# A change to a kernel

A Trainium2 kernel in Tile. Each change is traced through the code before it is run; then its result is given, and at the end why.

## The inputs

From the reference program:

~~~python
D_MODEL = 1024
BATCH = 1
SEQ = 512
DEPTH = 2
CHUNK = 64
RET_HEADS = 4
RET_DK = 128
RET_DV = 256
RET_QK = RET_HEADS * RET_DK
RET_V = RET_HEADS * RET_DV
ROPE_BASE = 10000.0
HG_HEADS = 8
HG_DK = 128
HG_DV = 128
HG_K = HG_HEADS * HG_DK
HG_V = HG_HEADS * HG_DV
HG_BLOCK = 16
SWA_HQ = 16
SWA_HKV = 4
SWA_HD = 64
SWA_Q = SWA_HQ * SWA_HD
SWA_KV = SWA_HKV * SWA_HD
SWA_WINDOW = 128
SWA_WIN_CHUNKS = SWA_WINDOW // CHUNK
D_FF = 2816
N_EXPERTS = 8
TOP_K = 2
D_EXP = 3584
N_DENSE = (DEPTH + 1) // 2
N_MOE = DEPTH // 2
LN_EPS = 1e-5
RMS_EPS = 1e-6
DN_ALPHA = (2.0 * DEPTH) ** 0.25
DN_BETA = (8.0 * DEPTH) ** -0.25
IN_SPLITS = (RET_QK, RET_QK, RET_V, RET_V,
             HG_K, HG_K, HG_V, HG_V,
             SWA_Q, SWA_KV, SWA_KV,
             D_MODEL, D_MODEL, D_MODEL)
N_IN = sum(IN_SPLITS)
kernel_name = "hybrid_retention_hgrn2_swa_moe_deepnorm"
_drawn_inputs = setup_inputs
def setup_inputs(seed: int = 0) -> dict:
    key = jax.random.key(seed)
    ks = jax.random.split(key, 24)
    f32 = jnp.float32
    D = D_MODEL
    def nrm(k, shape, scale):
        return jax.random.normal(k, shape, f32) * scale
    return {
        'x': nrm(ks[0], (BATCH, SEQ, D), 1.0),
        'ln_in_g': 1.0 + nrm(ks[1], (D,), 0.02),
        'ln_in_b': nrm(ks[2], (D,), 0.02),
        'w_in': nrm(ks[3], (DEPTH, D, N_IN), D ** -0.5),
        'ret_w_out': nrm(ks[4], (DEPTH, RET_V, D), DN_BETA * RET_V ** -0.5),
        'hgrn_lower_bounds': 1.0 + nrm(ks[5], (DEPTH, HG_K), 0.5),
        'hgrn_norm_g': 1.0 + nrm(ks[6], (DEPTH, HG_DV), 0.02),
        'hgrn_w_out': nrm(ks[7], (DEPTH, HG_V, D), DN_BETA * HG_V ** -0.5),
        'swa_sinks': nrm(ks[8], (DEPTH, SWA_HQ), 0.5),
        'swa_w_out': nrm(ks[9], (DEPTH, SWA_Q, D), DN_BETA * SWA_Q ** -0.5),
        'w_o': nrm(ks[10], (DEPTH, D, D), DN_BETA * D ** -0.5),
        'ln_mix_g': 1.0 + nrm(ks[11], (DEPTH, D), 0.02),
        'ln_mix_b': nrm(ks[12], (DEPTH, D), 0.02),
        'ffn_w_gate': nrm(ks[13], (N_DENSE, D, D_FF), D ** -0.5),
        'ffn_w_up': nrm(ks[14], (N_DENSE, D, D_FF), D ** -0.5),
        'ffn_w_down': nrm(ks[15], (N_DENSE, D_FF, D), DN_BETA * D_FF ** -0.5),
        'moe_router': nrm(ks[16], (N_MOE, D, N_EXPERTS), D ** -0.5),
        'moe_w_gate': nrm(ks[17], (N_MOE, N_EXPERTS, D, D_EXP), D ** -0.5),
        'moe_w_up': nrm(ks[18], (N_MOE, N_EXPERTS, D, D_EXP), D ** -0.5),
        'moe_w_down': nrm(ks[19], (N_MOE, N_EXPERTS, D_EXP, D), DN_BETA * D_EXP ** -0.5),
        'ln_ffn_g': 1.0 + nrm(ks[20], (DEPTH, D), 0.02),
        'ln_ffn_b': nrm(ks[21], (DEPTH, D), 0.02),
    }
def setup_inputs(seed=0):
    import zlib
    import numpy as np
    out = dict(_drawn_inputs(seed))
    spreads = {}
    factors = {'hgrn_norm_g': 8.0, 'swa_sinks': 8.0}
    for name, (base, spread) in spreads.items():
        noise = np.random.default_rng([zlib.crc32(name.encode()), seed]).standard_normal(out[name].shape)
        drawn = base * np.exp(spread * noise) if base else spread * noise
        out[name] = __import__('jax').numpy.asarray(drawn.astype(out[name].dtype))
    for name, factor in factors.items():
        out[name] = (out[name] * factor).astype(out[name].dtype)
    return out
~~~

## The kernel

This version passes the check below. Parts that the changes do not touch are left out, as marked.

~~~python
import math
from contextlib import ExitStack
import numpy as np
import concourse.bass as bass
import concourse.tile as tile
from concourse import mybir
F32 = mybir.dt.float32
FR = mybir.dt.float32r
BF = mybir.dt.bfloat16
F16 = mybir.dt.float16
I32 = mybir.dt.int32
U8 = mybir.dt.uint8
# ... lines 13 to 15 left out
PSUM = bass.MemoryType.PSUM
DRAM = bass.MemoryType.DRAM
P = 128
D = 1024
S = 512
NJ = S // P
KD = D // P
DEPTH = 2
RH, RDK, RDV = 4, 128, 256
HH = 8
HQ, HKV, HD = 16, 4, 64
GQ = HQ // HKV
DFF = 2816
KF = DFF // P
NE = 8
DEXP = 3584
KE = DEXP // P
LN_EPS = 1e-5
RMS_EPS = 1e-6
ALPHA = (2.0 * DEPTH) ** 0.25
# ... lines 36 to 41 stand in the diff
OFF = np.concatenate([[0], np.cumsum(SPLITS)]).tolist()
RQ, RK, RV, RG, HGQ, HGF, HGI, HGG, SQ, SK, SV, GA, GB, GC = range(14)
def swa_heads():
    return [(gp, i, par) for gp in range(HKV // 2) for i in range(GQ) for par in range(2)]
def col_chunk(w, cols):
    k = w.shape[0] // P
    return w[:, cols].reshape(k, P, len(cols)).transpose(1, 0, 2).reshape(P, -1)
def wide_chunks(w, cols, per):
    k = w.shape[0] // P
    t = w[:, cols].reshape(k // per, per, P, len(cols)).transpose(0, 2, 1, 3)
    return [t[i].reshape(P, -1) for i in range(k // per)]
def r_(a, n):
    return list(range(a, a + n))
def layer_stream(w_in, ret, hg, swa, w_o):
    def cols(part, a, n=128):
        return col_chunk(w_in, r_(OFF[part] + a, n))
    def wide(part, a):
        return wide_chunks(w_in, r_(OFF[part] + a, 512), 2)
    def gated(gate, wy):
        g = [cols(gate, 128 * d) for d in range(KD)]
        y = [col_chunk(wy, r_(128 * d, 128)) for d in range(KD)]
        o = g[:GATE_AHEAD]
        for d in range(KD):
            o.append(y[d])
            o += g[d + GATE_AHEAD:d + GATE_AHEAD + 1]
        return o
    def head(h):
        return [cols(HGF, 128 * h), cols(HGQ, 128 * h)]
    def ret_head(h):
        return [cols(RQ, 128 * h), cols(RK, 128 * h)]
    rows = []
    for gp, i, par in swa_heads():
        rows += r_(64 * ((2 * gp + par) * GQ + i), 64)
    out = wide(HGI, 0)
# ... lines 76 to 86 stand in the diff
        out += wide_chunks(w_o, r_(512 * half, 512), 2)
    return np.ascontiguousarray(np.stack(out))
def ffn_stream(wg, wu, wd):
    out = []
    for f in range(KF):
        out.append(col_chunk(wg, r_(128 * f, 128)))
        out.append(col_chunk(wu, r_(128 * f, 128)))
    for half in range(2):
        out += wide_chunks(wd, r_(512 * half, 512), 2)
    return np.ascontiguousarray(np.stack(out))
def moe_gu(wg, wu):
    a = wg.reshape(NE, KD, P, KE, P)
    b = wu.reshape(NE, KD, P, KE, P)
    t = np.stack([a, b], 0)
    return np.ascontiguousarray(t.transpose(1, 4, 0, 3, 2, 5)).reshape(NE, KE, 2, P, KD * P)
def moe_down(wd):
    t = wd.reshape(NE, 4, 7, P, KD, P)
    return np.ascontiguousarray(t.transpose(0, 4, 1, 3, 2, 5)).reshape(NE, KD, 4, P, 7 * P)
def constants():
    c = {}
    c["ident"] = np.eye(P, dtype=np.float32)
    half = RDK // 2
    inv = (1.0 / (np.float32(10000.0) ** np.linspace(0.0, 1.0, half, dtype=np.float32))).astype(np.float32)
    ang = np.arange(S, dtype=np.float32)[None, :] * inv[:, None]
    cs, sn = np.cos(ang).astype(np.float32), np.sin(ang).astype(np.float32)
    c["rot"] = np.stack([np.concatenate([cs, cs], 0), np.concatenate([-sn, sn], 0)], 1)
    t = np.arange(S)[None, :] - np.arange(P)[:, None]
    dec = []
    for h in range(RH):
        lg = math.log(1.0 - 2.0 ** (-5.0 - h))
        dec.append(np.where(t >= 0, np.exp(np.maximum(t, 0) * lg) * RDK ** -0.5, 0.0))
    c["decay"] = np.ascontiguousarray(np.stack(dec, 1)).astype(np.float32)
# ... lines 119 to 126 left out
    c["iota"] = np.ascontiguousarray(np.broadcast_to(np.arange(CAP, dtype=np.float32)[None, :], (P, CAP)))
    e = np.arange(NE, dtype=np.float32)
# ... lines 129 to 132 left out
    c["tok"] = tk
    return c
class Stream:
    def __init__(self, nc, pool, ahead, raws, parts, half):
        self.nc, self.pool, self.ahead, self.raws, self.parts, self.half = nc, pool, ahead, raws, parts, half
# ... lines 138 to 140 left out
    def _prep(self):
        nc = self.nc
        ap = self.todo.pop(0)
        n = ap.shape[-1]
        raw = self.pool.tile([P, 1024], F32, name="raw", bufs=self.raws)
        nc.sync.dma_start(raw[:, :n], ap)
        hi = self.pool.tile([P, 1024], FR, name="whi", bufs=self.parts)
        lo = self.pool.tile([P, 1024], F16 if self.half else FR, name="wlo", bufs=self.parts)
        if self.half:
            nc.scalar.activation(hi[:, :n], raw[:, :n], AF.Copy, scale=WS)
            nc.vector.scalar_tensor_tensor(lo[:, :n], raw[:, :n], WS, hi[:, :n].bitcast(F32),
                                           op0=OP.mult, op1=OP.subtract)
        else:
            nc.scalar.activation(hi[:, :n], raw[:, :n], AF.Copy)
            nc.vector.tensor_tensor(lo[:, :n], raw[:, :n], hi[:, :n].bitcast(F32), OP.subtract)
        self.ready.append((hi, lo))
    def fill(self, n=None):
        while self.todo and len(self.ready) < (n or self.ahead):
            self._prep()
    def take(self, n=1):
        self.fill(n)
        r = [self.ready.pop(0) for _ in range(n)]
# ... lines 163 to 166 left out
def body(tc, A, out, dbg=None):
    nc = tc.nc
    es = ExitStack()
    const = es.enter_context(tc.tile_pool(name="const", bufs=1))
    es_h = ExitStack()
    spool = es_h.enter_context(tc.tile_pool(name="stream", bufs=1))
    hpool = es_h.enter_context(tc.tile_pool(name="hT", bufs=1))
    psM = es.enter_context(tc.tile_pool(name="psM", bufs=4, space=PSUM))
# ... lines 175 to 181 stand in the diff
    def load_const(name, shape, dt=F32):
        t = const.tile(shape, dt, name=name)
        G.dma_start(t, A[name])
# ... lines 185 to 190 stand in the diff
    V.memset(eps_ln, LN_EPS)
    eps_rms = const.tile([P, 1], F32, name="eps_rms")
    V.memset(eps_rms, RMS_EPS)
    zero1 = const.tile([P, 1], F32, name="zero1")
    V.memset(zero1, 0.0)
    def split_evac(ps, hi, lo, src_f32=None):
        SC.activation(hi, ps, AF.Copy)
        V.tensor_tensor(lo, ps, hi.bitcast(F32), OP.subtract)
    def mm3(ps, whi, wlo, xhi, xlo, first, last):
        T.matmul(ps, whi, xhi, start=first, stop=False)
        T.matmul(ps, whi, xlo, start=False, stop=False)
        T.matmul(ps, wlo, xhi, start=False, stop=last)
    hbuf = []
    def ln_tile(pool, j, r, gb, bb, hT, to_out):
        st = pool.tile([P, 2, 6], F32, name="ln_st", bufs=2)
        for q in range(2):
            V.bn_stats(st[:, q], r[:, 512 * q:512 * q + 512])
        mv = pool.tile([P, 4], F32, name="ln_mv", bufs=2)
        V.bn_aggr(mv[:, 0:2], st)
# ... lines 210 to 213 left out
        if to_out is not None:
            SY.dma_start(to_out[j * P:(j + 1) * P], r)
            return
        SC.dma_start(hbuf[0][j * P:(j + 1) * P], r)
        for kk in range(2):
            tp = psM.tile([P, 4, P], F32, name="mx")
            for k in range(4):
                T.transpose(tp[:, k], r[:, (4 * kk + k) * P:(4 * kk + k + 1) * P], ident)
            split_evac(tp, hT[0][:, 4 * kk:4 * kk + 4, j * P:(j + 1) * P],
                       hT[1][:, 4 * kk:4 * kk + 4, j * P:(j + 1) * P])
    def new_hT():
        hi = hpool.tile([P, KD, S], FR, name="hThi")
        lo = hpool.tile([P, KD, S], FR, name="hTlo")
        return hi, lo
    def new_hbuf(n):
        hb = dram.tile([S, D], F32, name=f"hspill{n}")
        hbuf[:] = [hb]
    def proj_f(hT, kn=KD):
        whi, wlo = stream.next()
        ps = psA.tile([P, S], F32, name="acc")
# ... lines 234 to 239 stand in the diff
        pss = []
        for i in range(n):
            ps = psA.tile([P, S], F32, name="acc")
            pss.append(ps)
        for th in range(2):
            tk = slice(256 * th, 256 * th + 256)
            for ps, (whi, wlo) in zip(pss, ws):
                for k in range(KD):
                    sl = slice(k * P, (k + 1) * P)
                    mm3(ps[:, tk], whi[:, sl], wlo[:, sl], hT[0][:, k, tk], hT[1][:, k, tk], k == 0, k == KD - 1)
        return pss
    def proj_t(xT, kn, per, n):
        pss = []
        for j in range(NJ):
            ps = psA.tile([P, n], F32, name="acc")
            pss.append(ps)
        def tile_(j, k, w, q):
            tj = slice(j * P, (j + 1) * P)
            sl = slice(q * n, (q + 1) * n)
            T.matmul(pss[j], xT[0][:, k, tj], w[0][:, sl], start=(k == 0), stop=False)
            T.matmul(pss[j], xT[0][:, k, tj], w[1][:, sl], start=False, stop=False)
            T.matmul(pss[j], xT[1][:, k, tj], w[0][:, sl], start=False, stop=(k == kn - 1))
        nch = kn // per
        last = min(4, nch)
        for c in range(nch - last):
            w = stream.next()
# ... lines 266 to 276 stand in the diff
        SC.dma_start(gb, rows(g_ap))
        bb = pool.tile([P, D], F32, name="ln_b", bufs=1)
        SC.dma_start(bb, rows(b_ap))
        old = hbuf[0]
        rs = []
        for j in range(NJ):
            r = pool.tile([P, D], F32, name="ln_r", bufs=4)
            SC.dma_start(r, old[j * P:(j + 1) * P])
            rs.append(r)
        new_hbuf(nxt)
        for half in range(2):
            pss = proj_t(xT, kn, per, 512)
            for j in range(NJ):
                sl = slice(512 * half, 512 * half + 512)
                V.scalar_tensor_tensor(rs[j][:, sl], rs[j][:, sl], ALPHA, pss[j], op0=OP.mult, op1=OP.add)
        hT = new_hT()
        for j in range(NJ):
            ln_tile(pool, j, rs[j], gb, bb, hT, None)
            if after is not None:
                after(j, hT)
        return hT
    def add_stream(name, n):
        stream.add([A[name][i] for i in range(n)])
    add_stream("w_l0", A["w_l0"].shape[0])
    add_stream("w_ffn", A["w_ffn"].shape[0])
    add_stream("w_l1", A["w_l1"].shape[0])
    hT = new_hT()
    new_hbuf("in")
    with tc.tile_pool(name="ln0", bufs=1) as pool:
        rs = []
        for j in range(NJ):
            r = pool.tile([P, D], F32, name="ln_r", bufs=4)
            SY.dma_start(r, A["x"][j * P:(j + 1) * P])
            rs.append(r)
            if j == 0:
                gb = pool.tile([P, D], F32, name="ln_g", bufs=1)
                SY.dma_start(gb, rows(A["ln_in_g"]))
                bb = pool.tile([P, D], F32, name="ln_b", bufs=1)
                SY.dma_start(bb, rows(A["ln_in_b"]))
# ... lines 316 to 319 left out
    with tc.tile_pool(name="cm", bufs=1) as pool:
        cm = pool.tile([P, NJ, P], F32, name="cm")
        G.dma_start(cm, A["cmask"])
# ... lines 323 to 325 left out
    G.dma_start(hng, A["hgrn_norm_g"].rearrange("l d -> (l d)")[None, :].broadcast_to([P, DEPTH * P])
                .rearrange("p (l d) -> p l d", l=DEPTH))
    sinks = const.tile([P, DEPTH, 2, 2, GQ], F32, name="sinks")
    G.dma_start(sinks.rearrange("p l a b i -> p (l a b i)"), rows(A["sinks"]))
    lbt = const.tile([P, DEPTH, HH], F32, name="lbt")
    G.dma_start(lbt, A["lower"])
    lbs = const.tile([P, 6, HH], F32, name="lbs")
    ad = []
    for i in range(2):
        t = const.tile([P, NJ, P], F32, name=f"adiag{i}")
        V.memset(t, 0.0)
        ad.append(t)
# ... lines 338 to 349 left out
    rt = const.tile([P, KD, 2, NE], FR, name="rt")
    tri = const.tile([P, P], BF, name="tri")
    tok = const.tile([P, NJ, 2], BF, name="tokb")
    with tc.tile_pool(name="rtr", bufs=1) as pool:
        raw = pool.tile([P, KD, NE], F32, name="rraw")
        G.dma_start(raw, A["router"])
        SC.activation(rt[:, :, 0], raw, AF.Copy)
        V.tensor_tensor(rt[:, :, 1], raw, rt[:, :, 0].bitcast(F32), OP.subtract)
        tri32 = pool.tile([P, P], F32, name="tri32")
        G.dma_start(tri32, A["tri"])
        V.tensor_copy(tri, tri32)
        tok32 = pool.tile([P, NJ, 2], F32, name="tok32")
        G.dma_start(tok32, A["tok"])
        V.tensor_copy(tok, tok32)
# ... lines 364 to 367 left out
    def gated_norm(pool, o_j, n, gate_j, width):
        ss = pool.tile([P, 2, NJ], F32, name="ss", bufs=2)
        scr = pool.tile([P, width], F32, name="scr", bufs=1)
        for j in range(n):
            SC.activation(scr, o_j[j], AF.Square, accum_out=ss[:, 0, j:j + 1])
        SC.activation(ss[:, 1, :n], ss[:, 0, :n], AF.Sqrt, bias=eps_rms, scale=1.0 / width)
        V.reciprocal(ss[:, 1, :n], ss[:, 1, :n])
        for j in range(n):
            V.scalar_tensor_tensor(gate_j[j], o_j[j], ss[:, 1, j:j + 1], gate_j[j], op0=OP.mult, op1=OP.mult)
    def to_branch(gate, c0, br, k):
        tp = psM.tile([P, NJ, P], F32, name="mx")
        for j in range(NJ):
            T.transpose(tp[:, j], gate[:, j, c0:c0 + P], ident)
# ... lines 381 to 387 stand in the diff
    def ret_qk(pool, hT, rot):
        qk = []
        for which in range(2):
            ps = proj_f(hT)
            sw = pool.tile([P, S], F32, name="sw", bufs=2)
            SC.activation(sw[0:64], ps[64:128], AF.Copy)
            SC.activation(sw[64:128], ps[0:64], AF.Copy)
            t = pool.tile([P, S], F32, name="rqk", bufs=4)
            V.tensor_tensor(t, ps, rot[:, 0], OP.mult)
            G.tensor_tensor(sw, sw, rot[:, 1], OP.mult)
            G.tensor_tensor(t, t, sw, OP.add)
            qk.append(t)
        return qk
    def ret_head(pool, h, qk, v, g, decay):
        hh = h % 2
        q, k = qk
        pt = []
        for i in range(NJ):
            n = S - i * P
            ps = psM.tile([P, S], F32, name="mx")
            T.matmul(ps[:, :n], k[:, i * P:(i + 1) * P], q[:, i * P:], start=True, stop=True)
# ... lines 409 to 423 stand in the diff
        k = pool.tile([P, S], F32, name="hk", bufs=2)
        SC.activation(f, ps, AF.Sigmoid)
        SC.activation(k, ps, AF.Sigmoid, scale=-1.0)
        if layer > 0:
            V.tensor_scalar(f, f, lbs[:, 4, h:h + 1], lbs[:, 3, h:h + 1], op0=OP.mult, op1=OP.add)
            V.tensor_scalar(k, k, lbs[:, 4, h:h + 1], None, op0=OP.mult)
        ps = proj_f(hT)
        q = pool.tile([P, S], F32, name="hq", bufs=3)
# ... lines 432 to 438 stand in the diff
            return t.rearrange("p (b two h) -> p b two h", two=2, h=hw)
        def double(hw):
            nb = S // (2 * hw)
            cv, ev = bl(c, hw), bl(e, hw)
            G.tensor_tensor(ev[:, :, 0], ev[:, :, 0],
                            cv[:, :, 1, hw - 1:hw].broadcast_to([P, nb, hw]), OP.mult)
# ... lines 445 to 447 left out
        SC.activation(e1[:, :, 0], c1[:, :, 1], AF.Copy)
        G.memset(e1[:, :, 1], 1.0)
# ... lines 450 to 457 left out
        qd = pool.tile([P, S], F32, name="hqd", bufs=2)
        kd = pool.tile([P, S], F32, name="hkd", bufs=2)
        qdv, kdv = bl(qd, 16), bl(kd, 16)
        V.tensor_tensor(qdv[:, :, 0], qv[:, :, 0], rv[:, :, 0], OP.mult)
        V.tensor_tensor(qdv[:, :, 1], qv[:, :, 1], cv[:, :, 1], OP.mult)
        G.tensor_tensor(kdv[:, :, 0], kv[:, :, 0], ev[:, :, 0], OP.mult)
        V.tensor_tensor(kdv[:, :, 1], kv[:, :, 1], rv[:, :, 1], OP.mult)
        ql, kl = {}, {}
        for hw in (32, 64, 128, 256):
            double(hw // 2)
            nb = S // (2 * hw)
            ql[hw] = pool.tile([P, nb, hw], F32, name=f"ql{hw}", bufs=2)
# ... lines 470 to 475 stand in the diff
            T.matmul(pd[:, j], kd[:, j * P:(j + 1) * P], qd[:, j * P:(j + 1) * P], start=True, stop=True)
        V.copy_predicated(a, cmask, pd)
        pl = psM.tile([P, 2, NJ, 64], F32, name="mx")
        for j in range(NJ):
            T.matmul(pl[0:64, 0, j], kl[32][:, 2 * j:2 * j + 2].rearrange("p a b -> p (a b)"),
                     ql[32][:, 2 * j:2 * j + 2].rearrange("p a b -> p (a b)"), start=True, stop=True)
            T.matmul(pl[0:64, 1, j], kl[64][:, j], ql[64][:, j], start=True, stop=True)
        SC.activation(a[0:32, :, 32:64], pl[0:32, 0, :, 0:32], AF.Copy)
        SC.activation(a[64:96, :, 96:128], pl[32:64, 0, :, 32:64], AF.Copy)
        SC.activation(a[0:64, :, 64:128], pl[0:64, 1], AF.Copy)
        px = psM.tile([P, 2, 256], F32, name="mx")
        for i in range(2):
            T.matmul(px[:, i], kl[256][:, 0, i * P:(i + 1) * P], ql[256][:, 0], start=True, stop=True)
        ax = pool.tile([P, 2, 256], F32, name="ax", bufs=1)
        SC.activation(ax, px, AF.Copy)
        py = psM.tile([P, 2, P], F32, name="mx")
        for i in range(2):
# ... lines 493 to 498 stand in the diff
            if j % 2:
                terms.append((ay[:, j // 2], j - 1))
            if j >= 2:
                terms += [(ax[:, i, (j - 2) * P:(j - 1) * P], i) for i in range(2)]
            for n, (l, i) in enumerate(terms):
                T.matmul(po[:, j], l, v[:, i, hh * P:(hh + 1) * P], start=(n == 0), stop=(n == len(terms) - 1))
        gated_norm(pool, [po[:, j] for j in range(NJ)], NJ, [g[:, j, hh * P:(hh + 1) * P] for j in range(NJ)], P)
    def hgrn_gate(tok, layer, hT):
        g = token_major(tok, "tokg", hT, AF.Silu)
        for j in range(NJ):
# ... lines 509 to 539 stand in the diff
        khi, klo = [], []
        lo_, hi_ = slice(0, 64), slice(64, 128)
        for c in range(2):
            ps = proj_f(hT)
            for rp in (lo_, hi_):
                kh = pool.tile([P, S], FR, name="skh", bufs=4)
                kl = pool.tile([P, S], FR, name="skl", bufs=4)
                for dst in (lo_, hi_):
                    SC.activation(kh[dst], ps[rp], AF.Copy)
                for dst in (lo_, hi_):
                    V.tensor_tensor(kl[dst], ps[rp], kh[rp].bitcast(F32), OP.subtract)
                khi.append(kh)
                klo.append(kl)
        v = pool.tile([P, NJ, 256], F32, name="sv", bufs=1)
        for j, ps in enumerate(proj_t(hT, KD, 4, 256)):
            SC.activation(v[:, j], ps, AF.Copy)
# ... lines 556 to 562 stand in the diff
                for i2 in range(2):
                    qj = q[:, 2 * ii + i2, j * P:(j + 1) * P]
                    T.matmul(ps[:, i2, w0:], qj, khi[g][:, kw], start=True, stop=False)
# ... lines 566 to 572 stand in the diff
            V.tensor_scalar(st[:, 1], st[:, 0], -1.0, None, op0=OP.mult)
            V.tensor_tensor(st[:, 2], sk, st[:, 0], OP.subtract)
            SC.activation(st[:, 2], st[:, 2], AF.Exp)
            for i in range(GQ):
                SC.activation(s[:, i, w0:], s[:, i, w0:], AF.Exp, bias=st[:, 1, i:i + 1], scale=HD ** -0.5,
                              accum_out=st[:, 3, i:i + 1])
            V.tensor_tensor(st[:, 3], st[:, 3], st[:, 2], OP.add)
# ... lines 580 to 603 stand in the diff
                ps = proj_f(hT)
                for i, own, oth in ((2 * a, lo_, hi_), (2 * a + 1, hi_, lo_)):
# ... lines 606 to 625 stand in the diff
            if first:
                V.tensor_tensor(mg[d], ps, sg, OP.mult)
            else:
                V.tensor_tensor(sg, ps, sg, OP.mult)
                if fin is None:
                    G.tensor_tensor(mg[d], mg[d], sg, OP.add)
                else:
                    G.tensor_tensor(sg, mg[d], sg, OP.add)
                    SC.activation(fin[0][:, d], sg, AF.Copy)
                    V.tensor_tensor(fin[1][:, d], sg, fin[0][:, d].bitcast(F32), OP.subtract)
            if d + GATE_AHEAD < KD:
                gate()
    def pair(pool, name):
        hi = pool.tile([P, KD, S], FR, name=name + "hi", bufs=1)
        lo = pool.tile([P, KD, S], FR, name=name + "lo", bufs=1)
        return hi, lo
    def mixers(layer, hT, g_ap, b_ap, after=None):
        def pool_(name, side=None, waits="tile"):
            es_ = ExitStack()
            return es_, es_.enter_context(tc.tile_pool(name=name, bufs=1, reuse_waits=waits, side=side))
        e_bp, bp = pool_("mixb")
        e_tok, tok = pool_("tok", "right")
        v0 = token_major(tok, "tokv", hT, AF.Copy)
# ... lines 649 to 658 stand in the diff
        for d in range(KD):
# ... lines 660 to 685 stand in the diff
        e_ln, pool = pool_("lnp")
# ... lines 687 to 692 stand in the diff
            hi = pool.tile([P, KF, S], FR, name="hidhi")
            lo = pool.tile([P, KF, S], FR, name="hidlo")
            with tc.tile_pool(name="lnf", bufs=1, reuse_waits="tile") as lp:
                first = proj_f_halves(hT, 4)
                for f in range(KF):
                    pg = first.pop(0) if first else proj_f(hT)
                    t = lp.tile([P, S], F32, name="fg", bufs=2)
                    SC.activation(t, pg, AF.Silu)
                    pu = first.pop(0) if first else proj_f(hT)
                    V.tensor_tensor(t, pu, t, OP.mult)
                    SC.activation(hi[:, f], t, AF.Copy)
                    V.tensor_tensor(lo[:, f], t, hi[:, f].bitcast(F32), OP.subtract)
                return out_ln(lp, (hi, lo), KF, 2, g_ap, b_ap, "f")
    def overflow(pool, e, hT, ovd, acc):
        ow = pool.tile([P, NJ], F32, name="ow")
        SY.dma_start(ow, ovd[bass.ds(e, 1)].rearrange("o p j -> (o p) j"))
        def weight(ap, n):
            raw = pool.tile([P, 1024], F32, name="oraw")
            SY.dma_start(raw[:, :n], ap.rearrange("o p c -> (o p) c"))
            hi = pool.tile([P, 1024], FR, name="ohi")
            SC.activation(hi[:, :n], raw[:, :n], AF.Copy)
            lo = pool.tile([P, 1024], FR, name="olo")
            V.tensor_tensor(lo[:, :n], raw[:, :n], hi[:, :n].bitcast(F32), OP.subtract)
            return hi, lo
        half = KE // 4
        for part in range(4):
            hhi = pool.tile([P, half, S], FR, name="ohhi")
            hlo = pool.tile([P, half, S], FR, name="ohlo")
            for f in range(half):
                pss = []
                for q in range(2):
                    hi, lo = weight(A["w_gu"][bass.ds(e, 1), half * part + f, q], KD * P)
                    ps = psA.tile([P, S], F32, name="acc")
                    for k in range(KD):
                        sl = slice(k * P, (k + 1) * P)
                        mm3(ps, hi[:, sl], lo[:, sl], hT[0][:, k], hT[1][:, k], k == 0, k == KD - 1)
                    pss.append(ps)
                t = pool.tile([P, S], F32, name="ot")
                SC.activation(t, pss[0], AF.Silu)
                V.tensor_tensor(t, pss[1], t, OP.mult)
                SC.activation(hhi[:, f], t, AF.Copy)
                V.tensor_tensor(hlo[:, f], t, hhi[:, f].bitcast(F32), OP.subtract)
            for d in range(KD):
                ps = psA.tile([P, S], F32, name="acc")
                hi, lo = weight(A["w_dn"][bass.ds(e, 1), d, part], half * P)
                for f in range(half):
                    sl = slice(f * P, (f + 1) * P)
                    mm3(ps, hi[:, sl], lo[:, sl], hhi[:, f], hlo[:, f], f == 0, f == half - 1)
                t = pool.tile([P, S], F32, name="ot")
                SC.activation(t, ps, AF.Copy)
                tp = psM.tile([P, NJ, P], F32, name="mx")
                for j in range(NJ):
                    T.transpose(tp[:, j], t[:, j * P:(j + 1) * P], ident)
# ... lines 746 to 749 left out
    def route(j, hT):
        if j == 0:
            t = psM.tile([P, NJ, NE], F32, name="mx")
            route_ps.append(t)
        pl = route_ps[0][:, j]
        tj = slice(j * P, (j + 1) * P)
        for k in range(KD):
            mm3(pl, hT[0][:, k, tj], hT[1][:, k, tj], rt[:, k, 0], rt[:, k, 1], k == 0, k == KD - 1)
    def moe(hT, g_ap, b_ap):
        with tc.tile_pool(name="route", bufs=1, side="right") as mp, ExitStack() as psg_:
# ... lines 760 to 762 left out
            SC.activation(lg, route_ps[0], AF.Copy)
            dump("logits", lg)
# ... lines 765 to 783 left out
            pr = psM.tile([P, NJ, NE], F32, name="mx")
            for j in range(NJ):
                for i in range(j + 1):
                    T.matmul(pr[:, j], tri if i == j else ones, selb[:, i], start=(i == 0), stop=(i == j))
            rank = mp.tile([P, NJ, NE], F32, name="rank")
            SC.activation(rank, pr, AF.Copy)
            def gather(e):
                xg = mp.tile([P, KD, 2, CAP], FR, name="xg", bufs=2)
                xh = mp.tile([P, KD, CAP], F16, name="xh", bufs=2)
# ... lines 793 to 796 left out
                for b0, bn in blocks:
                    pi = psM.tile([P, 2], F32, name="mx")
                    for j in range(NJ):
                        T.matmul(pi[:bn], o1[:, j, b0:b0 + bn], tok[:, j], start=(j == 0), stop=(j == NJ - 1))
# ... lines 801 to 805 left out
                    G.indirect_dma_start(out=xt[:bn], out_offset=None, in_=hsrc[:, :],
                                         in_offset=bass.IndirectOffsetOnAxis(ap=ix[:bn, :1], axis=0))
                    for kk in range(2):
                        tp = psM.tile([P, 4, P], F32, name="mx")
                        for k in range(4):
                            T.transpose(tp[:, k, :bn], xt[:bn, (4 * kk + k) * P:(4 * kk + k + 1) * P],
                                        ident[:bn, :bn])
                        x0 = xg[:, 4 * kk:4 * kk + 4, 0, b0:b0 + bn]
                        SC.activation(x0, tp[:, :, :bn], AF.Copy, scale=XS)
                        V.scalar_tensor_tensor(xg[:, 4 * kk:4 * kk + 4, 1, b0:b0 + bn], tp[:, :, :bn], XS,
                                               x0.bitcast(F32), op0=OP.mult, op1=OP.subtract)
                        G.tensor_copy(xh[:, 4 * kk:4 * kk + 4, b0:b0 + bn],
# ... lines 818 to 820 left out
            dump("xg", xg[0][:, :, 0].bitcast(F32))
# ... lines 822 to 851 left out
            pc = psM.tile([P, NE], F32, name="mx")
            for j in range(NJ):
                T.matmul(pc, ones, selb[:, j], start=(j == 0), stop=(j == NJ - 1))
# ... lines 855 to 867 left out
            for j in range(NJ):
                SC.dma_start(acc[:, j], hsrc[j * P:(j + 1) * P])
                SC.activation(acc[:, j], acc[:, j], AF.Copy, scale=ALPHA)
            n_more = nc.values_load(nxi[0:1, 0:1], min_val=0, max_val=NE,
                                    skip_runtime_bounds_check_because="a comparison times the number of experts")
            with tc.tile_pool(name="over", bufs=1) as op_:
# ... lines 874 to 877 left out
            es_acc.close()
            es_h.close()
            e_st = ExitStack()
            stream = Stream(nc, e_st.enter_context(tc.tile_pool(name="stream2", bufs=1)), 3, 6, 4, True)
            for e in range(NE):
                stream.add([A["w_gu"][e, f, q] for f in range(KE) for q in range(2)])
                stream.add([A["w_dn"][e, d, c] for d in range(KD) for c in range(4)])
            stream.fill()
            psG = psg_.enter_context(tc.tile_pool(name="psG", bufs=2, space=PSUM))
            bp_ = ExitStack()
            bp = bp_.enter_context(tc.tile_pool(name="experts", bufs=1, reuse_waits="tile"))
            def flat(ps):
                return ps[:, :2 * CAP].rearrange("p (a c) -> p a c", a=2)
            def accumulate(jobs, n):
                for ps, w, x, first, last in jobs:
                    for k in range(n):
                        T.matmul(ps, w[0][:, k * P:(k + 1) * P], x(k)[0], start=(first and k == 0), stop=False)
                for ps, w, x, first, last in jobs:
                    for k in range(n):
                        T.matmul(ps[:, 0], w[1][:, k * P:(k + 1) * P], x(k)[1], start=False,
                                 stop=(last and k == n - 1))
            def expert(e, xs, nxt):
                xg, xh = xs
                hid = []
                for f in range(KE):
                    ps = psG.tile([P, 2, 512], F32, name="gu", bufs=2)
                    ws = stream.take(2)
                    accumulate([(flat(ps[:, q]), ws[q], lambda k: (xg[:, k], xh[:, k]), True, True)
                                for q in range(2)], KD)
                    t = bp.tile([P, 2, CAP], F32, name="gt", bufs=2)
                    SC.activation(t, ps[:, :, CAP:2 * CAP], AF.Copy)
                    V.tensor_tensor(t, ps[:, :, :CAP], t, OP.add)
                    s = bp.tile([P, CAP], F32, name="gs", bufs=2)
                    SC.activation(s, t[:, 0], AF.Silu, scale=1.0 / (WS * XS))
                    G.tensor_tensor(s, s, t[:, 1], OP.mult)
                    hd = bp.tile([P, 2, CAP], FR, name="hd", bufs=KE + 6)
                    SC.activation(hd[:, 0], s, AF.Copy, scale=1.0 / WS)
                    V.scalar_tensor_tensor(hd[:, 1], s, 1.0 / WS, hd[:, 0].bitcast(F32),
                                           op0=OP.mult, op1=OP.subtract)
                    hh = bp.tile([P, CAP], F16, name="hh", bufs=KE + 6)
                    G.tensor_copy(hh, hd[:, 0].bitcast(F32))
                    hid.append((hd, hh))
                    if f == KE // 2 and nxt is not None:
                        nxt.append(gather(e + 1))
                yt = bp.tile([P, KD, CAP], F32, name="yt", bufs=1)
                for d in range(KD):
                    ps = psM.tile([P, 512], F32, name="mx")
# ... lines 925 to 929 left out
                    SC.activation(yt[:, d], pv[:, 1], AF.Copy, scale=1.0 / (WS * XS))
                    V.scalar_tensor_tensor(yt[:, d], pv[:, 0], 1.0 / (WS * XS), yt[:, d], op0=OP.mult, op1=OP.add)
                for b0, bn in blocks:
                    ys = bp.tile([P, D], F32, name="ys", bufs=2)
                    for kk in range(2):
                        tp = psM.tile([P, 4, P], F32, name="mx")
                        for k in range(4):
                            T.transpose(tp[:bn, k], yt[:, 4 * kk + k, b0:b0 + bn], ident)
# ... lines 938 to 968 left out
    hT = mixers(0, hT, A["ln_mix_g"][0], A["ln_mix_b"][0])
    dump("hT_m0", hT[0].bitcast(F32))
    if stages >= 2:
        hT = dense_ffn(hT, A["ln_ffn_g"][0], A["ln_ffn_b"][0])
        dump("hT_f0", hT[0].bitcast(F32))
    if stages >= 3:
        hT = mixers(1, hT, A["ln_mix_g"][1], A["ln_mix_b"][1], route if stages >= 4 else None)
# ... lines 976 to 1010 left out
~~~

## The check

Each version is built for the chip and then run in the instruction-level simulator with its race detector on. The run must end, and the outputs must be finite and agree with the reference within bounds. A version can fail by a data race, a semaphore race, a deadlock, NaN or inf, wrong values, a read of memory that it has not written, or a refusal by the build. The simulator fills memory that was never written with NaN and refuses most reads of bytes that still belong to an earlier tile. Tile gives a tile its slot at its first write; tiles of one tag take their slots in the order in which the code first writes them, while other ready work may be reordered; a deadlock over slots is found when the kernel is built.

## Change 1, to the kernel above

~~~diff
--- before.py
+++ after.py
@@ -36,6 +36,7 @@
 CAP = 160
 NEG = -1e30
 GATE_AHEAD = 2
+LAT_H = 13.0
 WS = 4096.0
 XS = 1.0 / 64.0
 SPLITS = (512, 512, 1024, 1024, 1024, 1024, 1024, 1024, 1024, 256, 256, 1024, 1024, 1024)
@@ -76,11 +77,13 @@
     out += [cols(SK, 128 * c) for c in range(2)]
     out += wide_chunks(w_in, r_(OFF[SV], 256), 4)
     out += [cols(SQ, 128 * c) for c in range(8)]
-    out += head(0) + wide(HGG, 0) + head(1) + head(2) + wide(HGI, 512) + head(3)
-    out += head(4) + wide(HGG, 512) + head(5) + head(6) + head(7)
-    out += gated(GC, swa[rows])
+    out += wide(HGG, 0) + head(0) + head(1) + wide(HGI, 512)
+    out += head(2) + head(3) + wide(HGG, 512)
+    for h in range(4, HH):
+        out += head(h)
+    out += wide(RV, 0) + gated(GC, swa[rows])
     for half in range(2):
-        out += wide(RV, 512 * half) + ret_head(2 * half) + wide(RG, 512 * half) + ret_head(2 * half + 1)
+        out += (wide(RV, 512) if half else []) + ret_head(2 * half) + wide(RG, 512 * half) + ret_head(2 * half + 1)
     out += gated(GB, hg)
     out += gated(GA, ret)
     for half in range(2):
@@ -175,7 +178,7 @@
     dram = es.enter_context(tc.tile_pool(name="dram", bufs=1, space=DRAM))
     es_acc = ExitStack()
     psA = es_acc.enter_context(tc.tile_pool(name="psA", bufs=4, space=PSUM))
-    V, SC, G, T, SY = nc.vector, nc.scalar, nc.gpsimd, nc.tensor, nc.sync
+    V, SC, G, SY = nc.vector, nc.scalar, nc.gpsimd, nc.sync
     def dump(name, ap):
         if dbg is not None and name in dbg:
             G.dma_start(dbg[name], ap)
@@ -185,6 +188,50 @@
         return t
     ident = load_const("ident", [P, P])
     stream = Stream(nc, spool, 2, 3, 4, False)
+    es.enter_context(tc.manual_schedule(engines={mybir.EngineType.PE}))
+    class PE:
+        clock = 0.0
+        @classmethod
+        def matmul(cls, out_, lhsT, rhs, start, stop):
+            n = 1
+            for d in rhs.shape[1:]:
+                n *= d
+            t = n / 2400.0
+            if rhs.dtype == F32:
+                t *= 4
+            elif rhs.dtype == FR:
+                t = max(t, 0.107)
+            cls.clock += max(t, 0.03)
+            nc.tensor.matmul(out_, lhsT, rhs, start=start, stop=stop)
+        @classmethod
+        def transpose(cls, out_, in_, idn):
+            cls.clock += 0.107
+            nc.tensor.transpose(out_, in_, idn)
+    T = PE
+    later = []
+    flushing = []
+    def soon(after, fn, *a):
+        task = (PE.clock + after, fn, a)
+        if flushing:
+            later.insert(1, task)
+        else:
+            later.append(task)
+    def tick(budget=4.0):
+        end = PE.clock + budget
+        while PE.clock < end:
+            due = [t for t in later if t[0] <= PE.clock]
+            if not due:
+                return
+            task = max(due, key=lambda t: getattr(t[1], "prio", 0))
+            later.remove(task)
+            task[1](*task[2])
+    def flush():
+        later.sort(key=lambda t: -getattr(t[1], "prio", 0))
+        flushing.append(1)
+        while later:
+            _, fn, a = later.pop(0)
+            fn(*a)
+        flushing.clear()
     def rows(ap):
         return ap[None, :].broadcast_to([P, ap.shape[-1]])
     eps_ln = const.tile([P, 1], F32, name="eps_ln")
@@ -234,6 +281,7 @@
         for k in range(kn):
             sl = slice(k * P, (k + 1) * P)
             mm3(ps, whi[:, sl], wlo[:, sl], hT[0][:, k], hT[1][:, k], k == 0, k == kn - 1)
+        tick()
         return ps
     def proj_f_halves(hT, n):
         ws = stream.take(n)
@@ -266,11 +314,13 @@
             for j in range(NJ):
                 for q in range(per):
                     tile_(j, c * per + q, w, q)
+            tick()
         ws = stream.take(last)
         for j in range(NJ):
             for i, w in enumerate(ws):
                 for q in range(per):
                     tile_(j, (nch - last + i) * per + q, w, q)
+            tick()
         return pss
     def out_ln(pool, xT, kn, per, g_ap, b_ap, nxt, after=None):
         gb = pool.tile([P, D], F32, name="ln_g", bufs=1)
@@ -381,7 +431,7 @@
         tf = tp.rearrange("p a b -> p (a b)")
         split_evac(tf, br[0][:, k], br[1][:, k])
     def token_major(tok, name, hT, func):
-        t = tok.tile([P, NJ, 512], F32, name=name, bufs=2)
+        t = tok.tile([P, NJ, 512], F32, name=name)
         for j, ps in enumerate(proj_t(hT, KD, 2, 512)):
             SC.activation(t[:, j], ps, func)
         return t
@@ -409,15 +459,17 @@
             p = pool.tile([P, n], F32, name=f"rp{i}", bufs=1)
             V.tensor_tensor(p, ps[:, :n], decay[:, h, :n], OP.mult)
             pt.append(p)
-        os_ = []
-        for jj in range(2):
-            ps = psM.tile([P, 2, RDV], F32, name="mx")
-            for j in (2 * jj, 2 * jj + 1):
-                for i in range(j + 1):
-                    T.matmul(ps[:, j % 2], pt[i][:, (j - i) * P:(j - i + 1) * P],
-                             v[:, i, hh * RDV:(hh + 1) * RDV], start=(i == 0), stop=(i == j))
-                os_.append(ps[:, j % 2])
-        gated_norm(pool, os_, NJ, [g[:, j, hh * RDV:(hh + 1) * RDV] for j in range(NJ)], RDV)
+        def values():
+            os_ = []
+            for jj in range(2):
+                ps = psM.tile([P, 2, RDV], F32, name="mx")
+                for j in (2 * jj, 2 * jj + 1):
+                    for i in range(j + 1):
+                        T.matmul(ps[:, j % 2], pt[i][:, (j - i) * P:(j - i + 1) * P],
+                                 v[:, i, hh * RDV:(hh + 1) * RDV], start=(i == 0), stop=(i == j))
+                    os_.append(ps[:, j % 2])
+            gated_norm(pool, os_, NJ, [g[:, j, hh * RDV:(hh + 1) * RDV] for j in range(NJ)], RDV)
+        soon(3.5, values)
     def hgrn_in(pool, layer, h, hT):
         ps = proj_f(hT)
         f = pool.tile([P, S], F32, name="hf", bufs=3)
@@ -432,7 +484,6 @@
         SC.activation(q, ps, AF.Copy)
         return f, k, q
     def hgrn_head(pool, h, fkq, v, g):
-        hh = h % 4
         c, k, q = fkq
         e = pool.tile([P, S], F32, name="he", bufs=2)
         def bl(t, hw):
@@ -470,6 +521,9 @@
             kl[hw] = pool.tile([P, nb, hw], F32, name=f"kl{hw}", bufs=2)
             V.tensor_tensor(ql[hw], bl(q, hw)[:, :, 1], bl(c, hw)[:, :, 1], OP.mult)
             G.tensor_tensor(kl[hw], bl(k, hw)[:, :, 0], bl(e, hw)[:, :, 0], OP.mult)
+        soon(LAT_H, hgrn_scores, pool, h, qd, kd, ql, kl, v, g)
+    def hgrn_scores(pool, h, qd, kd, ql, kl, v, g):
+        hh = h % 4
         a = ad[h % 2]
         pd = psM.tile([P, NJ, P], F32, name="mx")
         for j in range(NJ):
@@ -493,6 +547,8 @@
             T.matmul(py[:, i], kl[128][:, i], ql[128][:, i], start=True, stop=True)
         ay = pool.tile([P, 2, P], F32, name="ay", bufs=1)
         SC.activation(ay, py, AF.Copy)
+        soon(2.5, hgrn_values, pool, hh, a, ax, ay, v, g)
+    def hgrn_values(pool, hh, a, ax, ay, v, g):
         po = psM.tile([P, NJ, P], F32, name="mx")
         for j in range(NJ):
             terms = [(a[:, j], j)]
@@ -509,31 +565,26 @@
             gv = g[:, j].rearrange("p (a d) -> p a d", a=4)
             G.tensor_tensor(gv, gv, hng[:, layer:layer + 1].broadcast_to([P, 4, P]), OP.mult)
         return g
-    def hgrn(pool, tok, layer, hT, v0):
-        vs, gs = [v0, None], [None, None]
-        def finish(h, x):
-            hgrn_head(pool, h, x, vs[h // 4], gs[h // 4])
+    def hgrn(pool, tok, layer, hT, v0, g0):
+        vs, gs = [v0, None], [g0, None]
         if layer > 0:
             lower_bounds()
-        for grp in range(2):
-            x = hgrn_in(pool, layer, 4 * grp, hT)
-            gs[grp] = hgrn_gate(tok, layer, hT)
-            finish(4 * grp, x)
-            for i in (1, 2):
-                finish(4 * grp + i, hgrn_in(pool, layer, 4 * grp + i, hT))
-            if grp == 0:
+        for h in range(HH):
+            if h == 2:
                 vs[1] = token_major(tok, "tokv", hT, AF.Copy)
-            finish(4 * grp + 3, hgrn_in(pool, layer, 4 * grp + 3, hT))
+            if h == HH // 2:
+                gs[1] = hgrn_gate(tok, layer, hT)
+            hgrn_head(pool, h, hgrn_in(pool, layer, h, hT), vs[h // 4], gs[h // 4])
         return gs
-    def retention(pool, tok, hT, rot, decay):
+    def retention(pool, tok, hT, rot, decay, v0):
         gs = []
         for half in range(2):
-            v = token_major(tok, "tokv", hT, AF.Copy)
+            v = token_major(tok[1], "tokv", hT, AF.Copy) if half else v0
             qk = ret_qk(pool, hT, rot)
-            g = token_major(tok, "tokg", hT, AF.Silu)
-            ret_head(pool, 2 * half, qk, v, g, decay)
+            g = token_major(tok[half], "tokg", hT, AF.Silu)
+            soon(0.0, ret_head, pool, 2 * half, qk, v, g, decay)
             qk = ret_qk(pool, hT, rot)
-            ret_head(pool, 2 * half + 1, qk, v, g, decay)
+            soon(4.5, ret_head, pool, 2 * half + 1, qk, v, g, decay)
             gs.append(g)
         return gs
     def swa(pool, layer, hT, br):
@@ -556,7 +607,7 @@
         def scores(g, j, q):
             w0 = P if j == 0 else 0
             nw = 256 - w0
-            s = pool.tile([P, GQ, 256], F32, name="ssb", bufs=3)
+            s = pool.tile([P, GQ, 256], F32, name="ssb", bufs=5)
             kw = slice((j - 1) * P + w0, (j + 1) * P)
             for ii in range(2):
                 ps = psM.tile([P, 2, 256], F32, name="mx")
@@ -566,7 +617,7 @@
                     T.matmul(ps[:, i2, w0:], qj, klo[g][:, kw], start=False, stop=True)
                 V.tensor_tensor(s[:, 2 * ii:2 * ii + 2, w0:], ps[:, :, w0:],
                                 wmask[:, None, w0:].broadcast_to([P, 2, nw]), OP.add)
-            st = pool.tile([P, 4, GQ], F32, name="sst", bufs=5)
+            st = pool.tile([P, 4, GQ], F32, name="sst", bufs=6)
             sk = sinks[:, layer, g // 2, g % 2]
             V.tensor_reduce(st[:, 0], s[:, :, w0:], AX.X, OP.max)
             V.scalar_tensor_tensor(st[:, 0], st[:, 0], HD ** -0.5, sk, op0=OP.mult, op1=OP.max)
@@ -580,24 +631,28 @@
             V.reciprocal(st[:, 3], st[:, 3])
             G.tensor_tensor(s[:, :, w0:], s[:, :, w0:], st[:, 3, :, None].broadcast_to([P, GQ, nw]), OP.mult)
             return s
-        def values(g, j, s):
-            gp, par = divmod(g, 2)
-            rp = slice(64 * par, 64 * par + 64)
+        def turn(g, j, s):
             us = [1] if j == 0 else [0, 1]
             pts = []
             for u in us:
                 tp = psM.tile([P, GQ, P], F32, name="mx")
                 for i in range(GQ):
                     T.transpose(tp[:, i], s[:, i, u * P:(u + 1) * P], ident)
-                pt = pool.tile([P, GQ, P], F32, name="spt", bufs=2)
+                pt = pool.tile([P, GQ, P], F32, name="spt", bufs=4)
                 SC.activation(pt, tp, AF.Copy)
-                pts.append(pt)
+                pts.append((u, pt))
+            soon(1.5, values, g, j, pts)
+        def values(g, j, pts):
+            gp, par = divmod(g, 2)
+            rp = slice(64 * par, 64 * par + 64)
             po = psM.tile([P, GQ, P], F32, name="mx")
-            for u, pt in zip(us, pts):
-                T.matmul(po[rp], v[:, j - 1 + u, 64 * g:64 * g + 64], pt, start=(u == us[0]), stop=(u == 1))
+            for u, pt in pts:
+                T.matmul(po[rp], v[:, j - 1 + u, 64 * g:64 * g + 64], pt, start=(u == pts[0][0]), stop=(u == 1))
             split_evac(po[rp], br[0][rp, gp * GQ:(gp + 1) * GQ, j * P:(j + 1) * P],
                        br[1][rp, gp * GQ:(gp + 1) * GQ, j * P:(j + 1) * P])
-        units = []
+        values.prio = 1
+        def unit(g, j, q):
+            soon(8.0, turn, g, j, scores(g, j, q))
         for g in range(HKV):
             q = pool.tile([P, GQ, S], FR, name="sqt", bufs=2)
             for a in range(2):
@@ -606,20 +661,19 @@
                     SC.activation(q[own, i], ps[own], AF.Copy)
                     V.tensor_tensor(q[oth, i], ps[own], q[own, i].bitcast(F32), OP.subtract)
             for j in range(NJ):
-                units.append((g, j, scores(g, j, q)))
-                if len(units) > 2:
-                    values(*units.pop(0))
-        while units:
-            values(*units.pop(0))
-    def gate_merge(pool, hT, br, mg, first, fin):
+                soon(1.5, unit, g, j, q)
+    def gate_merge(pool, hT, br, mg, first, fin, tasks=()):
         sgs = []
         def gate():
             ps = proj_f(hT)
             sg = pool.tile([P, S], F32, name="sg", bufs=GATE_AHEAD + 1)
             SC.activation(sg, ps, AF.Sigmoid)
             sgs.append(sg)
-        for _ in range(GATE_AHEAD):
+        tasks = list(tasks)
+        for i in range(GATE_AHEAD):
             gate()
+            for _ in range((len(tasks) + GATE_AHEAD - 1 - i) // (GATE_AHEAD - i)):
+                tasks.pop(0)()
         for d in range(KD):
             ps = proj_f(br)
             sg = sgs[d]
@@ -649,10 +703,14 @@
         e_swa, pool = pool_("swa")
         br = pair(bp, "br")
         swa(pool, layer, hT, br)
-        dump(f"swa{layer}", br[0].bitcast(F32))
+        g0 = hgrn_gate(tok, layer, hT)
+        flush()
         e_swa.close()
         e_hgr, pool = pool_("hgr")
-        gs = hgrn(pool, tok, layer, hT, v0)
+        e_tok2, tok2 = pool_("tok2", "right")
+        gs = hgrn(pool, tok2, layer, hT, v0, g0)
+        rv0 = token_major(tok, "tokv", hT, AF.Copy)
+        flush()
         e_hgr.close()
         e_mg, mgp = pool_("mgp")
         mg = []
@@ -660,26 +718,26 @@
             t = mgp.tile([P, S], F32, name=f"mg{d}")
             mg.append(t)
         gate_merge(bp, hT, br, mg, True, None)
+        dump(f"swa{layer}", br[0].bitcast(F32))
         br = pair(bp, "br")
         for h in range(HH):
-            to_branch(gs[h // 4], (h % 4) * P, br, h)
-        dump(f"hgrn{layer}", br[0].bitcast(F32))
+            soon(1.0 + 4 * h, to_branch, gs[h // 4], (h % 4) * P, br, h)
         e_ret, pool = pool_("ret")
         rot = pool.tile([P, 2, S], F32, name="rot")
         G.dma_start(rot, A["rot"])
         decay = pool.tile([P, RH, S], F32, name="decay")
         G.dma_start(decay, A["decay"])
-        gs = retention(pool, tok, hT, rot, decay)
+        gs = retention(pool, [tok, tok2], hT, rot, decay, rv0)
+        gate_merge(bp, hT, br, mg, False, None)
+        dump(f"hgrn{layer}", br[0].bitcast(F32))
+        br = pair(bp, "br")
+        flush()
         e_ret.close()
-        gate_merge(bp, hT, br, mg, False, None)
-        br = pair(bp, "br")
-        for k in range(KD):
-            to_branch(gs[k // 4], (k % 4) * P, br, k)
-        dump(f"ret{layer}", br[0].bitcast(F32))
-        e_tok.close()
+        tasks = [lambda k=k: to_branch(gs[k // 4], (k % 4) * P, br, k) for k in range(KD)]
         e_fin, fp = pool_("fin", "right")
         fin = pair(fp, "fin")
-        gate_merge(bp, hT, br, mg, False, fin)
+        gate_merge(bp, hT, br, mg, False, fin, tasks)
+        dump(f"ret{layer}", br[0].bitcast(F32))
         dump(f"mg{layer}", fin[0].bitcast(F32))
         e_mg.close()
         e_bp.close()
@@ -687,6 +745,8 @@
         hT = out_ln(pool, fin, KD, 2, g_ap, b_ap, f"m{layer}", after)
         e_ln.close()
         e_fin.close()
+        e_tok2.close()
+        e_tok.close()
         return hT
     def dense_ffn(hT, g_ap, b_ap):
         with tc.tile_pool(name="ffn", bufs=1, reuse_waits="tile") as pool:
~~~

### Trace

1. The hunks in order.
 - `LAT_H = 13.0`: a delay constant.
 - `layer_stream`: new chunk order for HGG, HGI and heads; `wide(RV, 0)` moves before `gated(GC, ...)`.
 - `T` becomes class `PE`, with a modelled clock, under `manual_schedule` for the tensor engine. `soon`, `tick` and `flush` are added.
 - `proj_f` and `proj_t` call `tick()`.
 - `token_major`: `bufs=2` dropped.
 - `ret_head`, `hgrn_head`: matmul parts deferred (tags `mx`, `rp*`, `ax`, `ay`, and the tiles in the list `ad`).
 - `hgrn`, `retention`: new order and pools `tok`/`tok2`.
 - `swa`: `ssb` 5, `sst` 6, `spt` 4; units, turns and values deferred.
 - `gate_merge`: gains `tasks`. `mixers`: flushes, `tok2`, later pool closes.

2. Does the weight order match the takes? After the SQ columns the code takes g0 (HGG 0), heads 0 and 1, `tokv` at `h == 2` (HGI 512), heads 2 and 3, the gate at `h == HH // 2` (HGG 512), heads 4 to 7, `rv0` (RV 0), then GC. The stream lists exactly that. Retention takes RQ/RK 0, RG 0, RQ/RK 1, RV 512, RQ/RK 2, RG 512, RQ/RK 3; `(wide(RV, 512) if half else [])` agrees. GB and GA follow. No deferred task calls `stream`, so their timing cannot shift it.

3. Clock costs. `proj_f` is 24 matmuls of 512 columns, 5.12 us; each j of `proj_t` is also 5.12. Scores in swa: 8 × 0.107 = 0.856. A turn: 0.428 (j=0) or 0.856. Values: 0.853 or 1.707. `hgrn_scores`: about 2.99. `hgrn_values`: 2.13. The order is fixed at build, so it can be run by hand.

4. Swa, zero at the end of g=0's projections; u, t, v are unit, turn, values.
 - 5.12: u0-u3, clock 8.54; turns due from 13.98. At 13.66 nothing is due.
 - 18.78: t0, t1, t2, v0, v1. Five `spt` tiles exist before v0 against four slots, so one `mx` bank waits; v0 needs one more. It proceeds.
 - 28.60: v2, t3, u4, u5. 38.00: v3, u6, u7, t4, t5. 47.82: v4, v5, u8, u9.
 - 57.21 (first j of the gate): u10, u11, t6, t7, t8, t9 (started at 61.065, under 61.213).

5. Can that last tick deadlock? At u11 the scores of units 6 to 11 are open, six `ssb` tiles against 5. Its two `mx` banks stay full until t6 frees s6. t6 comes next on the tensor engine and uses the two banks that u10 gives back, so s6 is read and u11 drains. Then t6, t7, t8, t9 make 2+2+1+2 = 7 `spt` tiles against 4: three `mx` banks hold unevacuated transposes. The next tick, 67.04, picks v6 first because `values.prio = 1`; `po` takes the fourth bank, its inputs are written, and its reads free two `spt` slots. Not a cycle, though only one bank is spare.

6. The rest of swa. 67.04: v6, v7, v8. 76.43: v9, u12, u13, u14 (s10 to s14 open, five). 85.82: u15 (sixth), t10, t11, t12, t13, v10. Again t10 frees s10 and the seven `spt` tiles leave one bank for v10. `flush` sorts to v11, v12, v13, t14, t15; `later.insert(1, task)` gives t14, t15, v14, v15: four `spt` tiles. It drains.

7. Is a `sqt` slot reused too early? q of g=3 takes the slot of g=1, read by u4 to u7. u7 is emitted in the tick of g=3's first `proj_f`, before `SC.activation(q[own, i], ...)`. q of g=2 follows u3 likewise.

8. Hgrn, zero at the flush. S0 is due 23.24, S1 at 33.48. Tick 25.6: S0, clock 28.59, values due 31.09. Tick 33.71: the list is [S1, values0], both due, and `max` keeps the first, so S1 precedes values0. Does S1 destroy what values0 reads? `a = ad[h % 2]` differs. `ax` and `ay` have one slot: S1's evacuations wait for values0, holding px and py; pd and pl drain, so `po` of head 0 gets a bank. values0 runs in the same tick (36.70 < 37.71). It drains.

9. Could S(h+2) precede values(h), overwriting `ad`? With E the end of head 2: S2 at E+15.36, S3 and values2 at E+23.47, values3 at E+33.7. Heads 4 and 5: S4, then S5 and values4, then values5 at 33.71. S6 at 46.08; S7 and values6 at 54.19; values7 in the last tick of `rv0`. No S(h+2) comes first. `hqd`, `ql*`, `kl*` have two slots; S4 and S5 are emitted before the elementwise work of heads 6 and 7.

10. One-slot `tokv` and `tokg`. v0 and g0 are in `tok`, the second halves in `tok2`. `rv0` reuses v0's slot after values3. Retention's first `tokg` reuses g0, which `to_branch` still reads; those are due at 1, 5, ..., 29. Two `proj_f` plus four j ticks reach 30.7, so all eight are emitted before the evacuation loop of `token_major`. This also answers whether hgrn's `br` is full before the GB merge, which no flush precedes: it is.

11. Retention tasks. ret_head 0 runs after the first projection of the next `ret_qk`, its values (3.5 later) after the second, ret_head 1 in the first j of the next `tokv`. So `rp*` is read before rewriting. ret_head 3 and its values fall in the GB merge, at the latest in `flush()`, before `e_ret.close()`. `br = pair(bp, "br")` first writes later, and the hgrn tasks hold the old pair as an argument.

12. GA tasks: counts (8+1)//2 = 4, then 4//1 = 4. All eight run before `proj_f(br)`. The flush has completed `gated_norm` into gs.

13. PSUM. Deferred tasks use only `mx`; `acc` tiles held by `proj_t` across a tick are other banks. The Trainium skill, on PSUM, says `first_mm` clears only the bank and quadrants of its own output, so a task between two of a projection's matmuls does not disturb its sums.

14. Space. Swa: `tok` is 16 KiB smaller, `ssb` +8, `spt` +4. Fin stage: stream 44, hT 32, bp 38, mgp 16, tok pools 32, fin 32 = 194 KiB, plus about 9 KiB of constants (some lines left out), near 203 of about 208. In bytes: 198656 + about 9200 = 207856 against about 212,800. It fits by about 5 KiB. Right-side closes are fin, tok2, tok: last in, first out.

15. Other tensor-engine work under program order: `out_ln`, `dense_ffn` and experts write each operand before its matmul in code order; `route_ps` holds one of four `mx` banks. Parts of moe are left out; the wrapper is legal for every printed call. Builder support for `manual_schedule` is unseen.

16. Weighing. No ordering fault is found; step 5 is the riskiest, with seven `spt` tiles on four slots and three `mx` banks blocked, closed by `values.prio = 1` and the fourth bank. Next come space in the fin stage and unseen lines under the fixed order. The forecast is a pass.

Verdict before the run: it passes the check (chance of passing: 77 in 100).

### Result

The version passed the check.

## Why change 1 passed

A near version deadlocked:

~~~text
DeadlockException: Deadlock detected!
Tile spt_893 (needed by I-894, InstActivation from kernel.py::637) is waiting for a slot of tag 'spt' (without tag= or offset=, a tile's tag is its name) of pool 'swa' (bufs=2); all of that tag's slots are held by spt_879, spt_886.
Tile whi_1144 (needed by I-1146, InstActivation from kernel.py::157) is waiting for a slot of tag 'whi' (without tag= or offset=, a tile's tag is its name) of pool 'stream' (bufs=4); all of that tag's slots are held by whi_1078, whi_809, whi_845, whi_981.
[cut]
~~~

From that version to this one (the hunks that bear on the fault; 7 others are left out):

~~~diff
--- before.py
+++ after.py
@@ -210,20 +210,27 @@
     T = PE
     later = []
+    flushing = []
     def soon(after, fn, *a):
-        later.append((PE.clock + after, fn, a))
+        task = (PE.clock + after, fn, a)
+        if flushing:
+            later.insert(1, task)
+        else:
+            later.append(task)
     def tick(budget=4.0):
         end = PE.clock + budget
         while PE.clock < end:
-            for i, (t, fn, a) in enumerate(later):
-                if t <= PE.clock:
-                    later.pop(i)
-                    fn(*a)
-                    break
-            else:
+            due = [t for t in later if t[0] <= PE.clock]
+            if not due:
                 return
+            task = max(due, key=lambda t: getattr(t[1], "prio", 0))
+            later.remove(task)
+            task[1](*task[2])
     def flush():
+        later.sort(key=lambda t: -getattr(t[1], "prio", 0))
+        flushing.append(1)
         while later:
             _, fn, a = later.pop(0)
             fn(*a)
+        flushing.clear()
     def rows(ap):
         return ap[None, :].broadcast_to([P, ap.shape[-1]])
@@ -603,5 +608,5 @@
             w0 = P if j == 0 else 0
             nw = 256 - w0
-            s = pool.tile([P, GQ, 256], F32, name="ssb", bufs=3)
+            s = pool.tile([P, GQ, 256], F32, name="ssb", bufs=5)
             kw = slice((j - 1) * P + w0, (j + 1) * P)
             for ii in range(2):
@@ -613,5 +618,5 @@
                 V.tensor_tensor(s[:, 2 * ii:2 * ii + 2, w0:], ps[:, :, w0:],
                                 wmask[:, None, w0:].broadcast_to([P, 2, nw]), OP.add)
-            st = pool.tile([P, 4, GQ], F32, name="sst", bufs=5)
+            st = pool.tile([P, 4, GQ], F32, name="sst", bufs=6)
             sk = sinks[:, layer, g // 2, g % 2]
             V.tensor_reduce(st[:, 0], s[:, :, w0:], AX.X, OP.max)
@@ -634,5 +639,5 @@
                 for i in range(GQ):
                     T.transpose(tp[:, i], s[:, i, u * P:(u + 1) * P], ident)
-                pt = pool.tile([P, GQ, P], F32, name="spt", bufs=2)
+                pt = pool.tile([P, GQ, P], F32, name="spt", bufs=4)
                 SC.activation(pt, tp, AF.Copy)
                 pts.append((u, pt))
@@ -646,4 +651,5 @@
             split_evac(po[rp], br[0][rp, gp * GQ:(gp + 1) * GQ, j * P:(j + 1) * P],
                        br[1][rp, gp * GQ:(gp + 1) * GQ, j * P:(j + 1) * P])
+        values.prio = 1
         def unit(g, j, q):
             soon(8.0, turn, g, j, scores(g, j, q))
~~~

The easiest place to break is the swa ticks, where the PE order is fixed. A `turn` needs `spt` slots that only an earlier unit's `values` frees, and until then its transposed `mx` bank stays full.

Near version: its `tick` ran the first due entry in list order. At clock 18.78 that gives turns 0 to 3, then units 4 and 5, with `values` 0 queued behind them. Four turns make 1+2+2+2 = 7 `spt` tiles on `bufs=2`, so five transposes await evacuation with four `mx` banks. No bank is left for the transposes and `po` that precede the freeing reads. The message matches: `spt_893` waits, held by `spt_879` and `spt_886`; the `whi` wait is likely downstream. The exact tick is likely, not named.

This version has `values.prio = 1` with `max(due, ...)` and `spt` `bufs=4`. At 18.78 turns 0 to 2 make five tiles, one bank waits, then values 0 runs. The worst ticks (57.21 and 85.82) make seven tiles, blocking three banks; `po` of the next `values` takes the fourth. `flush` sorts `values` first and `later.insert(1, task)` leaves four tiles for t14 and t15. `ssb` 5 and `sst` 6 keep at most one unit waiting for an `ssb` slot and none for `sst`.

The rule, from the code and the message: on a fixed order, blocked `mx` tiles plus the one needed next must fit four banks.

The trace in hindsight. Two details are false, and neither changes the verdict. Step 9 puts values7 in the last tick of `rv0`. On its own clock the four ticks fall at 46.08, 54.19, 64.43 and 71.68, and values7 is due at 59.68, so it runs in the third. Step 3 gives 5.12 us for each j of every `proj_t`; swa's `v`, with 256 columns, costs 24 × 0.107 = 2.57, and it comes before any task is deferred. Steps 4 to 6 decided it; a recount of the ticks gives the same orders (57.21: u10, u11, t6, t7, t8, t9; 85.82: u15, t10 to t13, v10) and 2+2+1+2 = 7 tiles against four slots. Step 14 rests on left-out constants ("about 9 KiB"), and step 15 left moe and `manual_schedule` open; the pass settles both for the build and simulator. Step 8 and the rest of step 9 recount correctly too: `hgrn_scores` 2.99, `hgrn_values` 2.13. Chip behaviour was not run.

To carry over. When a change fixes one engine's order and defers its work, run each tick and flush by hand and count tiles waiting for a slot against PSUM banks, leaving one bank for the instruction that frees a slot.
